# A change to a kernel

A Trainium2 kernel in raw Bass. Each change is traced through the code before it is run; then its result is given, and at the end why.

## The inputs

From the reference program:

~~~python
D_MODEL = 1024
BATCH = 1
SEQ = 256
DEPTH = 2
DEC_BATCH = 8
DEC_SEQ = 1
PAST_LEN = 2048
PAGE_SIZE = 128
HEAD_DIM = 64
D_A = 3 * D_MODEL // 8
D_B = D_MODEL // 4
D_C = D_MODEL - D_A - D_B
N_HEADS_B = D_B // HEAD_DIM
CONV_A = 3
CONV_C = 31
CHUNK = 128
D_IN = 3 * D_A + 2 * D_B + 2 * D_C
D_PLE = 256
D_FF = 11 * D_MODEL // 4
N_EXPERTS = 8
TOP_K = 2
D_EXPERT = 2 * D_MODEL
N_DENSE = (DEPTH + 1) // 2
N_MOE = DEPTH // 2
EPS = 1e-6
kernel_name = 'hybrid_conv_chunkmlp_conformer_decoder_step'
_drawn_inputs = setup_inputs
def setup_inputs(seed: int = 0) -> dict:
    key = jax.random.key(seed)
    ks = iter(jax.random.split(key, 40))
    f32 = jnp.float32
    def nrm(shape, scale):
        return jax.random.normal(next(ks), shape, f32) * scale
    def gain(shape):
        return 1.0 + nrm(shape, 0.05)
    return {
        'x_prompt': nrm((BATCH, SEQ, D_MODEL), 1.0),
        'x_sample': nrm((DEC_BATCH, DEC_SEQ, D_MODEL), 1.0),
        'state_conv_a': nrm((DEPTH, DEC_BATCH, CONV_A - 1, D_A), 1.0),
        'state_conv_c': nrm((DEPTH, DEC_BATCH, CONV_C - 1, D_C), 1.0),
        'p_prompt': nrm((DEPTH, BATCH, SEQ, D_PLE), 1.0),
        'p_sample': nrm((DEPTH, DEC_BATCH, DEC_SEQ, D_PLE), 1.0),
        'g_mix': gain((DEPTH, D_MODEL)),
        'w_in': nrm((DEPTH, D_MODEL, D_IN), D_MODEL ** -0.5),
        'w_conv_a': nrm((DEPTH, CONV_A, D_A), CONV_A ** -0.5),
        'w_s': nrm((DEPTH, N_HEADS_B, CHUNK, CHUNK), CHUNK ** -0.5),
        'b_s': 1.0 + nrm((DEPTH, N_HEADS_B, CHUNK), 0.1),
        'g_ln_b': gain((DEPTH, D_B)),
        'b_ln_b': nrm((DEPTH, D_B), 0.02),
        'w_conv_c': nrm((DEPTH, CONV_C, D_C), CONV_C ** -0.5),
        'b_conv_c': nrm((DEPTH, D_C), 0.02),
        'g_ln_c': gain((DEPTH, D_C)),
        'b_ln_c': nrm((DEPTH, D_C), 0.02),
        'g_out': gain((DEPTH, D_MODEL)),
        'w_o': nrm((DEPTH, D_MODEL, D_MODEL), D_MODEL ** -0.5),
        'g_ffn': gain((DEPTH, D_MODEL)),
        'w_ff_gate': nrm((N_DENSE, D_MODEL, D_FF), D_MODEL ** -0.5),
        'w_ff_up': nrm((N_DENSE, D_MODEL, D_FF), D_MODEL ** -0.5),
        'w_ff_down': nrm((N_DENSE, D_FF, D_MODEL), D_FF ** -0.5),
        'w_router': nrm((N_MOE, D_MODEL, N_EXPERTS), D_MODEL ** -0.5),
        'w_ex_gate': nrm((N_MOE, N_EXPERTS, D_MODEL, D_EXPERT), D_MODEL ** -0.5),
        'w_ex_up': nrm((N_MOE, N_EXPERTS, D_MODEL, D_EXPERT), D_MODEL ** -0.5),
        'w_ex_down': nrm((N_MOE, N_EXPERTS, D_EXPERT, D_MODEL), D_EXPERT ** -0.5),
        'g_ple': gain((DEPTH, D_MODEL)),
        'w_ple_gate': nrm((DEPTH, D_MODEL, D_MODEL), D_MODEL ** -0.5),
        'w_ple_proj': nrm((DEPTH, D_PLE, D_MODEL), D_PLE ** -0.5),
        'g_final': gain((D_MODEL,)),
    }
def setup_inputs(seed=0):
    import zlib
    import numpy as np
    out = dict(_drawn_inputs(seed))
    spreads = {}
    factors = {'b_ln_b': 2.878, 'b_ln_c': 2.879, 'g_ple': 5.619}
    for name, (base, spread) in spreads.items():
        noise = np.random.default_rng([zlib.crc32(name.encode()), seed]).standard_normal(out[name].shape)
        drawn = base * np.exp(spread * noise) if base else spread * noise
        out[name] = __import__('jax').numpy.asarray(drawn.astype(out[name].dtype))
    for name, factor in factors.items():
        out[name] = (out[name] * factor).astype(out[name].dtype)
    return out
~~~

## The kernel

This version passes the check below. Parts that the changes do not touch are left out, as marked.

~~~python
from contextlib import ExitStack, nullcontext
import concourse.bass as bass
from concourse import mybir
F32 = mybir.dt.float32
F32R = mybir.dt.float32r
I32 = mybir.dt.int32
ALU = mybir.AluOpType
ACT = mybir.ActivationFunctionType
AX_X = mybir.AxisListType.X
P = 128
D_MODEL, SEQ, DEPTH, NB = 1024, 256, 2, 8
HEAD = 64
D_A, D_B = 3 * D_MODEL // 8, D_MODEL // 4
D_C = D_MODEL - D_A - D_B
TAPS_A, TAPS_C = 3, 31
D_PLE, D_FF, N_EXP, D_EXP = 256, 11 * D_MODEL // 4, 8, 2 * D_MODEL
EPS = 1e-6
T = SEQ + NB
KD = D_MODEL // P
CA, CB, CC = D_A // P, D_B // P, D_C // P
NHEAD = D_B // HEAD
CHUNKS = SEQ // P
KF, KE, KP = D_FF // P, D_EXP // P, D_PLE // P
# ... lines 24 to 30 left out
PRE_MOE = (2 * (KD * (3 * CA + 2 * CB + 2 * CC) + KP * KD + KD * KD) + 3 * KF * KD + KD * KD) // WBLOCKS
# ... lines 32 to 59 left out
GROUPS = (range(CA), range(CA, CA + CB), range(CA + CB, KD))
ROW_ORDER = [k for g in GROUP_ORDER for k in GROUPS[g]]
LAST_BANKS = (2, 4, 3, 5, 6, 7, 0, 1)
assert UNIT_SLOTS % RING == 0 and PRE_MOE % RING == 0 and UNIT_Q % SPLITS == 0 and KF % 2 == 0
PAR = {}
_at = 0
for _name, _n in (("g_mix", KD), ("g_ln_b", CB), ("b_ln_b", CB), ("b_conv_c", CC), ("g_ln_c", CC),
                  ("b_ln_c", CC), ("g_out", KD), ("g_ffn", KD), ("g_ple", KD), ("g_final", KD),
                  ("w_conv_a", CA * TAPS_A), ("w_conv_c", CC * TAPS_C), ("b_s", CB * P), ("w00", CB),
# ... lines 69 to 72 left out
NST_A, NST_C = CA * NB * (TAPS_A - 1), CC * NB * (TAPS_C - 1)
N_ZC, N_ZAB = 2 * CC, 3 * CA + 2 * CB
BASE = []
_at = 0
for _l in range(DEPTH):
    _b = {}
    for _name, _n in (("zc", N_ZC), ("zab", N_ZAB), ("pp", KD), ("wo", KD),
# ... lines 80 to 83 left out
    BASE.append(_b)
BANKS = 4
_k = {"zc": KD, "zab": KD, "pp": KP, "wo": KD, "ff": KD, "down": KH, "ff2": KD, "down2": KH, "ple": KD}
NEED = []
_t = 0
for _b in BASE:
    _ends = sorted((v, n) for n, v in _b.items())
    for _i, (_v, _n) in enumerate(_ends):
        _stop = _ends[_i + 1][0] if _i + 1 < len(_ends) else _v + KD
        for _c in range(_v, _stop):
            _t += _k[_n]
            NEED.append(-(-_t // QBLOCKS))
DENSE_Q = PRE_MOE * QUARTERS
# ... lines 97 to 103 stand in the diff
SPLIT_Q = [q for q in range(DENSE_Q) if not in_fp32(q)]
SPLIT_AT = -len(SPLIT_Q) % SPLITS
def splits(q):
    return sum(s < q for s in SPLIT_Q)
def dense_quarters(chunk):
    return splits(min(NEED[chunk] + AHEAD, DENSE_Q))
def tail_quarters(k):
    return min(k + 1 + AHEAD, TAIL_SLOTS * QUARTERS)
def build(nc, wstream, x_in, p_in, par_in, state_in, y_out, a_prompt, a_sample, c_prompt, c_sample, v_sample):
    xn_rows = nc.dram_tensor("xn_rows", [T, ROW], F32, kind="Internal").ap()
    y_rows = nc.dram_tensor("y_rows", [1 + UNITS * CAP, D_MODEL], F32, kind="Internal").ap()
    with ExitStack() as ctx:
        def sb(name, shape, dt=F32):
            return ctx.enter_context(nc.sbuf_tensor(name, shape, dt))
        def sem(name):
            return ctx.enter_context(nc.semaphore(name))
# ... lines 120 to 130 left out
        sq = sb("sq", [P, KD, T])
        pp = sb("pp", [P, KD, T])
# ... lines 133 to 135 left out
        sta = sb("sta", [P, CA, NB, TAPS_A - 1])
        stc = sb("stc", [P, CC, NB, TAPS_C - 1])
        xa = sb("xa", [P, CA, NB, TAPS_A])
        xc = sb("xc", [P, CC, NB, TAPS_C])
        apad = sb("apad", [P, CA, TAPS_A - 1 + SEQ])
        cpad = sb("cpad", [P, CC, TAPS_C - 1 + SEQ])
# ... lines 142 to 149 left out
        before = sb("before", [P, P])
        ident = sb("ident", [P, P])
        eps = sb("eps", [P, 1])
        iota = sb("iota", [P, CAP])
        lt8 = sb("lt8", [P, N_EXP, N_EXP])
        cv = sb("cv", [P, CC, T])
        lnb = sb("lnb", [P, CB, T])
        small = sb("small", [P, 1024])
        ycat = work[:, 0:KD * T].rearrange("p (c t) -> p c t", t=T)
        zb = work[:, KD * T:(KD + 2 * CB) * T].rearrange("p (c t) -> p c t", t=T)
        ntok = [work[:, KD * T:KD * T + ROW], gz_tile[:, :, :].rearrange("p c t -> p (c t)")[:, 0:ROW], work[:, 0:ROW]]
        sq_row = sq[:, :, :].rearrange("p c t -> p (c t)")
        g_rows = [t[:, i, :] for t in (pe_in, sig, up, lnb) for i in range(2)]
        onehot = cv[:, :, :].rearrange("p c t -> p (c t)")[:, 0:TT * CAP].rearrange("p (j t) -> p j t", t=CAP)
# ... lines 164 to 190 left out
        assert _s[0] >= 2 * T
# ... lines 192 to 199 left out
        warm = cut(2)
# ... lines 201 to 206 left out
        assert _s[0] <= 1024
# ... lines 208 to 211 left out
        def cols(l, name):
            o, n = PAR[name]
            return par[:, l, o:o + n]
        consts = sem("consts_ready")
        loaded = [sem(f"layer_inputs_loaded_{l}") for l in range(DEPTH)]
        par_loaded = [sem(f"parameters_loaded_{l}") for l in range(DEPTH)]
        x_loaded = [sem(f"x_loaded_{i}") for i in range(2)]
        first_quarter = sem("first_quarter_landed")
        landed = [sem(f"slot_landed_{i}") for i in range(RING)]
        tail_landed = sem("second_tail_slot_landed")
        dense = {n: sem(f"{n}_dense") for n in ("hi", "lo", "used")}
        tail = {n: sem(f"{n}_tail") for n in ("hi", "lo", "used")}
        acc_ready = sem("acc_ready")
        acc_evac = sem("acc_evacuated")
        dve_step = sem("dve_step")
        stored = sem("stored")
        flag_ready = sem("flag_ready")
        sq_sum = sem("squares_summed")
        y_gained, y_pool, y_out_stored = (sem(n) for n in ("y_gained", "y_products_by_gpsimd", "y_out_stored"))
# ... lines 231 to 236 stand in the diff
            "mean", "centred", "squared", "variance", "root_v", "scaled", "ln_b", "vt", "vtok", "mixed",
            "y_c", "y_a", "y_b", "ys_sq", "y_ms", "y_root", "y_normed", "sq_ffn",
            "gh_ple", "sq_ple", "sig_ple", "tails", "w_sT")} for l in range(DEPTH)]
        L[0].update({n: sem(n) for n in ("gh_ffn", "silu", "hid_f32", "hid_hi", "hid", "hid2")})
        L[1].update({n: sem(n) for n in ("y_fin_sq", "y_fin_h")})
        F = {n: sem(n) for n in ("ms_fin", "root_fin", "y_fin", "normed", "turned", "ntok", "logits",
                                 "exp_in", "exp_out", "member", "ranks", "xn_stored", "row_ids",
                                 "cleared", "logits_t", "logits_copied", "roots_turned", "row_scales", "first_scales")}
        pair_landed = sem("pair_rows_landed")
        F.update({n: sem(n) for n in ("early_turned", "early_added", "spread", "last_y", "sums_turned", "h_added", "hi_ple")})
        M = {n: sem(f"{n}_moe") for n in (
            "hi", "lo", "used", "onehot", "indexed", "slot_tok", "rows_landed", "rows_turned", "xg_hi", "xg_lo",
# ... lines 249 to 254 stand in the diff
            for i in range(2):
                c = slice(i * KD // 2, (i + 1) * KD // 2)
                sp.dma_start(h[:, c, :], x_in[:, c, :]).then_inc(x_loaded[i], 16)
            def layer_inputs(l):
                sp.dma_start(sta[:, :, :, :], state_in[l, :, 0:NST_A].rearrange(
                    "p (c b k) -> p c b k", c=CA, b=NB)).then_inc(loaded[l], 16)
                sp.dma_start(stc[:, :, :, :], state_in[l, :, NST_A:NST_A + NST_C].rearrange(
                    "p (c b k) -> p c b k", c=CC, b=NB)).then_inc(loaded[l], 16)
# ... lines 263 to 274 left out
            def wait_consumed(slot):
                qs = range(slot * QUARTERS, (slot + 1) * QUARTERS)
                whole = [q for q in qs if in_fp32(q)]
                if whole:
                    sp.wait_ge(acc_ready, sum(n <= whole[-1] + 1 for n in NEED))
# ... lines 280 to 287 left out
            sp.wait_ge(acc_ready, BASE[0]["pp"] + KD)
            sp.wait_ge(L[0]["glu"], 2 * CC)
# ... lines 290 to 323 left out
            for c in range(0, KD, 4):
# ... lines 325 to 327 left out
                sp.dma_start(y_out[:, c:c + 4, :], ycat[:, c:c + 4, :]).then_inc(y_out_stored, 16)
            sp.wait_ge(y_out_stored, 2 * 16)
        @block.gpsimd
        def _(pool):
            for d, t in ones.items():
                pool.memset(t[:, :], 1.0 / d).then_inc(consts, 1)
            pool.memset(eps[:, :], EPS).then_inc(consts, 1)
# ... lines 335 to 339 left out
            pool.memset(cpad[:, :, 0:TAPS_C - 1], 0.0).then_inc(consts, 1)
# ... lines 341 to 353 left out
            for l in range(DEPTH):
# ... lines 355 to 359 left out
                pool.wait_ge(S["glu"], 2 * CC)
                pool.dma_start(c_prompt[l], cpad[:, :, SEQ:SEQ + TAPS_C - 1]).then_inc(stored, 16)
                pool.dma_start(c_sample[l], xc[:, :, :, :]).then_inc(stored, 16)
                pool.wait_ge(S["ln_b"], CB)
                pool.dma_start(v_sample[l], lnb[:, :, SEQ:T]).then_inc(stored, 16)
                pool.wait_ge(S["y_a"], 1)
                pool.dma_start(a_prompt[l], apad[:, :, SEQ:SEQ + TAPS_A - 1]).then_inc(stored, 16)
# ... lines 367 to 394 left out
            def sum_rows(ids, units, landed_before):
                for i in range(2):
                    if i:
                        pool.wait_ge(pair_landed, landed_before + 16 * TT)
                    for j in range(TT):
                        pool.indirect_dma_start(out=y_sum[j][0:TOKS[j], :], out_offset=None,
                                                in_=y_rows[0:1 + units * CAP, :],
                                                in_offset=bass.IndirectOffsetOnAxis(ap=ids[0:TOKS[j], i, j:j + 1], axis=0),
                                                compute_op=ALU.add if i else ALU.bypass).then_inc(pair_landed, 16)
# ... lines 404 to 422 left out
            for k in range(KD - Y_POOL, KD):
                pool.tensor_tensor(ycat[:, k, :], ycat[:, k, :], rstd[:, :], ALU.mult).then_inc(y_pool, 1)
# ... lines 425 to 477 left out
        def experts(pe, S, first, end):
# ... lines 479 to 520 left out
            with nullcontext(first) if last_unit else pe.Fori(first, end) as u:
                for q in range(UNIT_Q):
# ... lines 523 to 534 left out
                    for i in range(2):
                        cols_ = slice(i * 512, (i + 1) * 512)
                        if q < DOWN_Q0:
                            k, last = 2 * (r % 4) + i, KD - 1
                            out, xh, xl = bank[2 * (n % 2) + r // 4], xg_hi[:, k, :], xg_lo[:, k, :]
                        else:
                            k, last = q - DOWN_Q0, KE - 1
# ... lines 542 to 564 left out
        def _(pe):
# ... lines 566 to 568 left out
            def project_fp32(first_chunk, n_chunks, rows, waits=None, order=None):
                for i in range(n_chunks):
                    c = first_chunk + i
                    if c >= BANKS:
                        pe.wait_ge(acc_evac, c - BANKS + 1)
# ... lines 574 to 590 left out
            def project(first_chunk, n_chunks, hi, lo, waits=None, S=dense, after=None, waited=0):
                for i in range(n_chunks):
                    c = first_chunk + i
                    if c >= BANKS:
                        pe.wait_ge(acc_evac, c - BANKS + 1)
# ... lines 596 to 640 left out
            for l in range(DEPTH):
# ... lines 642 to 648 left out
                def projected(first, end):
                    for c in range(first, end):
                        if c < SPLIT_FROM:
                            project_fp32(B["zab"] + c, 1, gz)
                        else:
                            project(B["zab"] + c, 1, *ghs, rows_lo if c == SPLIT_FROM else None, waited=KD * 2 * l)
# ... lines 655 to 754 left out
        def result_rows(act, u, half, y_ready=M["y_tok"]):
            act.wait_ge(M["down"], 2 * u + (half + 1))
            act.wait_ge(M["y_free"], u + 1)
            nc.scalar.activation(y_tok[:, half * 512:(half + 1) * 512], bank[6 + half][:, :],
                                 ACT.Copy, scale=out_scale).then_inc(y_ready, 1)
        def expert_functions(act, S, first, end):
            def high(u, q):
# ... lines 762 to 765 left out
                nc.scalar.activation(whi[:, q % SPLITS, :], quarter_at(q), ACT.Copy).then_inc(S["hi"], 1)
# ... lines 767 to 780 left out
            with nullcontext(first) if last_unit else act.Fori(first, end) as u:
                nc.scalar.activation(warm[:, 0:1], eps[:, :], ACT.Silu)
                for q in range(UNIT_Q):
                    n, r = divmod(q, GROUP_Q)
                    if r == 2 and 1 <= n <= NG:
                        act.wait_ge(S["turned"], NG * u + n)
                        nc.scalar.activation(hexp_hi[:, 4 * n - 4:4 * n, :].rearrange("p c t -> p (c t)"),
                                             bank[4][:, :], ACT.Copy).then_inc(S["hexp_hi"], 1)
# ... lines 789 to 791 left out
                    if q == 2:
# ... lines 793 to 796 left out
                        nc.scalar.activation(out_scale, x_rows[:, D_MODEL:ROW], ACT.Copy, scale=slot_gate[:, 0:1]).then_inc(
                            S["row_scale"], 1)
                    if r == 4 and n < NG:
# ... lines 800 to 804 left out
                        nc.scalar.activation(sg, bank[2 * (n % 2)][:, :], ACT.Silu, scale=row_scale).then_inc(
                            S["silu"], 1)
                    if last_unit and q == SPREAD_Q + 2:
                        act.wait_ge(F["early_turned"], 1)
                        nc.scalar.activation(spread, bank[5][:, 0:T], ACT.Copy).then_inc(F["spread"], 1)
# ... lines 810 to 818 left out
        def _(act):
            def root_of(src, dst, ready, signal):
                act.wait_ge(*ready)
                nc.scalar.activation(dst, src[:, 0:T], ACT.Sqrt, bias=eps[:, :]).then_inc(signal, 1)
            guesses = [0]
            def guess_of(src, dst, half, ready, signal):
                act.wait_ge(*ready)
                nc.scalar.activation(dst, src[:, 0:T], ACT.Abs_reciprocal_sqrt, bias=eps[:, :]).then_inc(guessed, 1)
                guesses[0] += 1
                act.wait_ge(guessed, guesses[0])
                nc.scalar.activation(half, dst, ACT.Square, scale=0.5 ** 0.5).then_inc(signal, 1)
            done_hi = [0]
            def high_upto(n, S=dense):
                for i in range(done_hi[0], n):
                    q = SPLIT_Q[i] if S is dense else (PRE_MOE + N_EXP * UNIT_SLOTS) * QUARTERS + i
                    s = q // QUARTERS
                    if S is not dense and q % QUARTERS == 0:
                        act.wait_ge(tail_landed, 16)
                    if S is dense and (q % QUARTERS == 0 or in_fp32(q - 1)):
                        act.wait_ge(landed[s % RING], 16 * (s // RING + 1))
                    if i >= SPLITS:
                        act.wait_ge(S["used"], i - SPLITS + 2)
                    at = (i + SPLIT_AT if S is dense else i) % SPLITS
                    nc.scalar.activation(whi[:, at, :], quarter_at(q), ACT.Copy).then_inc(S["hi"], 1)
                done_hi[0] = max(done_hi[0], n)
            def embedding_rows(l, k):
                chunk = BASE[l]["pp"] + k
                act.wait_ge(acc_ready, chunk + 1)
                act.wait_ge(acc_evac, chunk)
                if k == 0:
                    act.wait_ge(L[l]["taps"], 1)
                nc.scalar.activation(pp[:, k, :], bank[chunk % BANKS][:, 0:T], ACT.Copy).then_inc(acc_evac, 1)
            def token_rows(j, half, b):
# ... lines 852 to 856 left out
                nc.scalar.activation(ntok[j][0:TOKS[j], half * 512:(half + 1) * 512], bank[b][0:TOKS[j], :],
                                     ACT.Copy).then_inc(F["ntok"], 1)
            def final_rows(k):
                nc.scalar.activation(ycat[:, k, :], h[:, k, :], ACT.Copy, scale=col(0, "g_final", k)).then_inc(y_gained, 1)
            act.wait_ge(consts, 17)
            nc.scalar.activation(warm[:, 0:1], eps[:, :], ACT.Abs_reciprocal_sqrt)
            for k in range(KD):
                if k % 4 == 0:
                    act.wait_ge(x_loaded[k // 4], 16)
                nc.scalar.activation(sq[:, k, :], h[:, k, :], ACT.Square).then_inc(L[0]["sq_mix"], 1)
            for l in range(DEPTH):
                S, B = L[l], BASE[l]
                def high_rows(first, end):
                    for k in range(first, end):
                        act.wait_ge(S["gh_mix"], k + 1)
                        nc.scalar.activation(gh_hi[:, k, :], gz[k], ACT.Copy).then_inc(rows_hi, 1)
# ... lines 873 to 877 left out
                act.wait_ge(loaded[l], 48)
                if l:
                    act.wait_ge(L[l - 1]["tails"], 1)
                nc.scalar.activation(xa[:, :, :, 0:TAPS_A - 1], sta[:, :, :, :], ACT.Copy).then_inc(states_copied, 1)
                nc.scalar.activation(xc[:, :, :, 0:TAPS_C - 1], stc[:, :, :, :], ACT.Copy).then_inc(states_copied, 1)
                for c in range(CC):
# ... lines 884 to 911 stand in the diff
                act.wait_ge(S["centred"], 2)
                nc.scalar.activation(sq[:, CA + CB:KD, :], cv[:, :, :], ACT.Square).then_inc(S["squared"], 1)
                guess_of(bank[5], root[:, :], rstd2[:, :], (S["variance"], 2), S["root_v"])
                nc.scalar.activation(warm[:, 0:1], eps[:, :], ACT.Silu)
                act.wait_ge(S["scaled"], 2)
                for c in range(CC):
                    nc.scalar.activation(ycat[:, CA + CB + c, :], cv[:, c, :], ACT.Silu, bias=col(l, "b_ln_c", c),
                                         scale=col(l, "g_ln_c", c)).then_inc(S["y_c"], 1)
                def square_rows(g, ready):
                    act.wait_ge(*ready)
                    c = slice(GROUPS[g][0], GROUPS[g][-1] + 1)
                    nc.scalar.activation(sq[:, c, :], ycat[:, c, :], ACT.Square).then_inc(S["ys_sq"], 1)
                def group_guess(i, guess, half):
                    guess_of(bank[GROUP_BANKS[GROUP_ORDER[i]]], guess, half, (S["y_ms"], i + 1), S["y_root"])
                square_rows(2, (S["y_c"], CC))
                nc.scalar.activation(warm[:, 0:1], eps[:, :], ACT.Abs_reciprocal_sqrt)
# ... lines 928 to 938 left out
                high_upto(dense_quarters(B["pp"] + KD - 1))
                for k in range(KD):
                    act.wait_ge(S["y_normed"], ROW_ORDER.index(k) + 1)
                    nc.scalar.activation(hid_hi[:, k, :], ycat[:, k, :], ACT.Copy).then_inc(rows_hi, 1)
                for k in range(KD):
                    high_upto(dense_quarters(B["wo"] + k))
                    q = k - (KD - AHEAD)
                    if l and q >= 0:
# ... lines 947 to 949 left out
                        nc.scalar.activation(whi[:, q, :], quarter_at(q), ACT.Copy).then_inc(M["hi"], 1)
                    act.wait_ge(acc_evac, B["wo"] + k + 1)
                    nc.scalar.activation(sq[:, k, :], h[:, k, :], ACT.Square).then_inc(S["sq_ffn"], 1)
                    if l and k == 2:
                        nc.scalar.activation(warm[:, 0:1], eps[:, :], ACT.Sqrt)
# ... lines 955 to 957 left out
                if l == 0:
                    guess_of(bank[4], root[:, :], rstd[:, :], (S["ms"], 2), S["root"])
                    for half, (ff, down, hid) in enumerate((("ff", "down", "hid"), ("ff2", "down2", "hid2"))):
                        for f in range(KH):
                            high_upto(dense_quarters(B[ff] + 2 * f))
                            act.wait_ge(acc_evac, B[ff] + 2 * f + 1)
# ... lines 964 to 967 left out
                            high_upto(dense_quarters(B[ff] + 2 * f + 1))
                            act.wait_ge(S["hid_f32"], n + 1)
                            if half and f == 0:
                                act.wait_ge(acc_evac, B["down"] + KD)
                            nc.scalar.activation(hid_hi[:, f, :], zb[:, 2 + n % 2, :], ACT.Copy).then_inc(S["hid_hi"], 1)
                        for k in range(KD):
                            high_upto(dense_quarters(B[down] + k))
                            if half:
                                act.wait_ge(acc_evac, B[down] + k + 1)
                                nc.scalar.activation(sq[:, k, :], h[:, k, :], ACT.Square).then_inc(S["sq_ple"], 1)
                else:
# ... lines 979 to 983 left out
                    nc.scalar.activation(warm[:, 1:2], eps[:, :], ACT.Exp)
# ... lines 985 to 997 left out
                    for _ in range(AHEAD):
                        act.nop().then_inc(tail["hi"], 1)
                    done_hi[0] = AHEAD
                    for k in range(KD):
                        act.wait_ge(F["h_added"], k + 1)
                        nc.scalar.activation(gh_hi[:, k, :], h[:, k, :], ACT.Copy, scale=col(l, "g_ple", k)).then_inc(
                            F["hi_ple"], 1)
                        nc.scalar.activation(sq[:, k, :], h[:, k, :], ACT.Square).then_inc(S["sq_ple"], 1)
# ... lines 1006 to 1008 left out
                for k in range(KD):
# ... lines 1010 to 1013 left out
                    act.wait_ge(acc_evac, B["ple"] + k + 1)
# ... lines 1015 to 1017 left out
                    if k:
                        act.wait_ge(made, k)
                        nc.scalar.activation(sq[:, k - 1, :], h[:, k - 1, :], ACT.Square).then_inc(done, 1)
# ... lines 1021 to 1023 left out
                nc.scalar.activation(sq[:, KD - 1, :], h[:, KD - 1, :], ACT.Square).then_inc(done, 1)
# ... lines 1025 to 1127 left out
        def expert_rows(dve, link, S, first, end):
# ... lines 1129 to 1160 left out
            with nullcontext(first) if last_unit else dve.Fori(first, end) as u:
                for q in range(UNIT_Q):
# ... lines 1163 to 1179 left out
                    if last_unit:
                        if q == IDS_Q:
                            early_rows(link)
                        for half in range(2):
                            if q == EARLY_Q[half] + 1:
                                for b in range(4):
                                    k = half * 4 + b
                                    dve.wait_ge(F["early_turned"], k + 2)
                                    v.tensor_tensor(h[:, k, :], h[:, k, :], bank[b][:, 0:T], ALU.add).then_inc(
# ... lines 1189 to 1194 left out
        def _(dve):
            steps = [0]
            def link(ins):
                steps[0] += 1
                ins.then_inc(dve_step, 1)
                dve.wait_ge(dve_step, steps[0])
            def tick(ins):
                steps[0] += 1
                ins.then_inc(dve_step, 1)
# ... lines 1204 to 1218 left out
            def sum_square(ready, k):
                if 1 <= k < KD - 1:
# ... lines 1221 to 1224 left out
                    nc.vector.tensor_tensor(sq[:, 0, :], sq[:, 0, :], sq[:, k, :], ALU.add).then_inc(sq_sum, 1)
            def mix_gain(l, k):
                nc.vector.tensor_scalar(gz[k], h[:, k, :], col(l, "g_mix", k), None, ALU.mult).then_inc(L[l]["gh_mix"], 1)
            def reciprocal_root(ready, src, dst=rstd[:, :], guess=root[:, :]):
                dve.wait_ge(*ready)
                link(nc.vector.scalar_tensor_tensor(dst, src[:, 0:T], EPS, dst, ALU.add, ALU.mult))
                link(nc.vector.scalar_tensor_tensor(dst, dst, 1.5, guess, ALU.subtract, ALU.mult, reverse0=True))
            def evacuate(chunk, dst, scale=rstd):
# ... lines 1233 to 1235 left out
                nc.vector.tensor_tensor(dst, bank[chunk % BANKS][:, 0:T], scale[:, :], ALU.mult).then_inc(acc_evac, 1)
            def add_to_h(chunk, k):
                low_upto(splits(NEED[chunk]))
                dve.wait_ge(acc_ready, chunk + 1)
                nc.vector.tensor_tensor(h[:, k, :], h[:, k, :], bank[chunk % BANKS][:, 0:T], ALU.add).then_inc(acc_evac, 1)
                dve.wait_ge(acc_evac, chunk + 1)
# ... lines 1242 to 1247 left out
            for l in range(DEPTH):
# ... lines 1249 to 1251 left out
                    for k in range(first, end):
                        dve.wait_ge(rows_hi, KD * 2 * l + k + 1)
                        nc.vector.tensor_tensor(gh_lo[:, k, :], gz[k], gh_hi[:, k, :].bitcast(F32),
                                                ALU.subtract).then_inc(rows_lo, 1)
                low_rows(0, ROWS_FIRST[l])
                reciprocal_root((S["root"], 1), bank[4])
# ... lines 1258 to 1268 stand in the diff
                        k, newest[0] = taps_done[c], c
                        taps_done[c] += 1
                        src, dst = cpad[:, c, k:k + SEQ], cv[:, c, 0:SEQ]
                        if k == 0:
                            last[c] = tick(nc.vector.tensor_scalar(dst, src, wc[:, c, 0:1], col(l, "b_conv_c", c),
                                                                   ALU.mult, ALU.add))
                        else:
                            dve.wait_ge(dve_step, last[c])
                            last[c] = tick(nc.vector.scalar_tensor_tensor(dst, src, wc[:, c, k:k + 1], dst,
                                                                          ALU.mult, ALU.add))
                for c in range(CC):
                    evacuate(B["zc"] + 2 * c, pp[:, 2 * c, :])
                    if c == 0:
                        dve.wait_ge(states_copied, 2 * l + 2)
                    some_taps(6 if c else 0, c)
                    evacuate(B["zc"] + 2 * c + 1, pp[:, 2 * c + 1, :])
                    some_taps(2 if c else 0, c)
                    dve.wait_ge(S["sigmoid_zc"], c + 1)
                    dve.wait_ge(acc_evac, B["zc"] + 2 * c + 1)
                    nc.vector.tensor_tensor(cpad[:, c, TAPS_C - 1:], pp[:, 2 * c, 0:SEQ], sig[:, c % 2, 0:SEQ],
                                            ALU.mult).then_inc(S["glu"], 1)
                    nc.vector.tensor_tensor(xc[:, c, :, TAPS_C - 1], pp[:, 2 * c, SEQ:T], sig[:, c % 2, SEQ:T],
                                            ALU.mult).then_inc(S["glu"], 1)
# ... lines 1292 to 1297 stand in the diff
                    w = wc.unsqueeze(2).to_broadcast([P, CC, NB, TAPS_C])
                    for c in range(CC):
                        i = nc.vector.tensor_tensor(pv[:, c], xc[:, c], w[:, c], ALU.mult)
                    link(i)
# ... lines 1302 to 1313 stand in the diff
                    [P, CB, T]), ALU.subtract).then_inc(S["centred"], 1)
                wa = cols(l, "w_conv_a").rearrange("p (c k) -> p c k", k=TAPS_A)
                at = B["zab"] + 2 * CB
# ... lines 1317 to 1329 stand in the diff
                        reciprocal_root((S["root_v"], 1), bank[5], rstd2[:, :])
                        dve.wait_ge(S["centred"], 1)
                        nc.vector.tensor_tensor(lnb[:, :, :], lnb[:, :, :], rstd2[:, :].unsqueeze(1).to_broadcast(
                            [P, CB, T]), ALU.mult).then_inc(S["scaled"], 1)
                        low_upto(dense_quarters(at + 1))
                def mix_a(c):
                    evacuate(at + 2 * CA + c, ycat[:, c, :])
                    for k in range(TAPS_A):
                        src, dst = apad[:, c, k:k + SEQ], up[:, 0, 0:SEQ]
                        link(nc.vector.tensor_scalar(dst, src, wa[:, c, 0:1], None, ALU.mult) if k == 0 else
                             nc.vector.scalar_tensor_tensor(dst, src, wa[:, c, k:k + 1], dst, ALU.mult, ALU.add))
                    pv = prod[:, 0:NB * TAPS_A].rearrange("p (b k) -> p b k", k=TAPS_A)
                    link(nc.vector.tensor_tensor(pv, xa[:, c], wa[:, c, :].unsqueeze(1).to_broadcast([P, NB, TAPS_A]),
                                                 ALU.mult))
                    link(nc.vector.tensor_reduce(up[:, 0, SEQ:T], pv, AX_X, ALU.add))
                    dve.wait_ge(acc_evac, at + 2 * CA + c + 1)
                    i = nc.vector.tensor_tensor(ycat[:, c, :], ycat[:, c, :], up[:, 0, :], ALU.mult)
                    if c == CA - 1:
                        i.then_inc(S["y_a"], 1)
# ... lines 1349 to 1355 stand in the diff
                nc.vector.tensor_tensor(cv[:, :, :], cv[:, :, :], bank[4][:, 0:T].unsqueeze(1).to_broadcast([P, CC, T]),
                                        ALU.subtract).then_inc(S["centred"], 1)
                mix_a(1)
                reciprocal_root((S["root_v"], 2), bank[5], rstd2[:, :])
                dve.wait_ge(S["centred"], 2)
                nc.vector.tensor_tensor(cv[:, :, :], cv[:, :, :], rstd2[:, :].unsqueeze(1).to_broadcast([P, CC, T]),
# ... lines 1362 to 1365 left out
                bs = cols(l, "b_s").rearrange("p (c t) -> p c t", t=P)
                for t in range(CHUNKS):
                    for j in range(2):
                        rows = slice(HEAD * j, HEAD * (j + 1))
                        src = bank[6 + t][rows, :].rearrange("p (c j t) -> p j c t", j=2, t=P)[:, j]
                        nc.vector.tensor_tensor(ycat[rows, CA:CA + CB, t * P:(t + 1) * P], src, bs[rows], ALU.add)
                for c in range(CB):
                    i = nc.vector.tensor_scalar(ycat[:, CA + c, SEQ:T], lnb[:, c, SEQ:T], col(l, "w00", c),
                                                bs[:, c, 0:1], ALU.mult, ALU.add)
                link(i)
                dve.wait_ge(S["gelu"], 2 * CB)
                nc.vector.tensor_tensor(ycat[:, CA:CA + CB, :], ycat[:, CA:CA + CB, :], zb[:, CB:2 * CB, :],
                                        ALU.mult).then_inc(S["y_b"], 1)
                dve.wait_ge(S["y_c"], CC)
                dve.wait_ge(S["y_a"], 1)
                dve.wait_ge(S["y_b"], 1)
                def normed_rows(i, dst, guess):
                    g = GROUP_ORDER[i]
                    reciprocal_root((S["y_root"], i + 1), bank[GROUP_BANKS[g]], dst, guess)
                    for c in GROUPS[g]:
                        nc.vector.scalar_tensor_tensor(ycat[:, c, :], ycat[:, c, :], col(l, "g_out", c), dst,
# ... lines 1387 to 1390 left out
                dve.wait_ge(acc_evac, B["wo"])
                for k in range(KD):
                    dve.wait_ge(rows_hi, KD * (2 * l + 1) + k + 1)
                    nc.vector.tensor_tensor(hid_lo[:, k, :], ycat[:, k, :], hid_hi[:, k, :].bitcast(F32),
                                            ALU.subtract).then_inc(rows_lo, 1)
                dve.wait_ge(acc_evac, B["wo"])
                for k in range(KD):
# ... lines 1398 to 1411 left out
                    low_upto(dense_quarters(B["wo"] + k))
                if l == 0:
                    reciprocal_root((S["root"], 2), bank[4])
                if l == 0:
                    def hidden_low(n):
                        dve.wait_ge(S["hid_hi"], n + 1)
                        f = n % KH
                        nc.vector.tensor_tensor(hid_lo[:, f, :], zb[:, 2 + n % 2, :], hid_hi[:, f, :].bitcast(F32),
                                                ALU.subtract).then_inc(S["hid2" if n >= KH else "hid"], 1)
                    for half, (ff, down) in enumerate((("ff", "down"), ("ff2", "down2"))):
                        for f in range(KH):
# ... lines 1423 to 1428 left out
                            low_upto(dense_quarters(B[ff] + 2 * f))
                            evacuate(B[ff] + 2 * f + 1, zb[:, n % 2, :])
                            dve.wait_ge(acc_evac, B[ff] + 2 * f + 2)
                            dve.wait_ge(S["silu"], n + 1)
                            nc.vector.tensor_tensor(zb[:, 2 + n % 2, :], zb[:, n % 2, :], sig[:, n % 2, :],
                                                    ALU.mult).then_inc(S["hid_f32"], 1)
                            if f < KH - 1:
                                low_upto(dense_quarters(B[ff] + 2 * f + 1))
                        hidden_low(half * KH + KH - 1)
                        low_upto(dense_quarters(B[ff] + KF - 1))
# ... lines 1439 to 1444 left out
                else:
# ... lines 1446 to 1452 left out
                    def sum_and_split(turned):
# ... lines 1454 to 1460 left out
                        for k in range(KD):
                            dve.wait_ge(F["sums_turned"], turned + KD if turned else k + 1)
                            nc.vector.tensor_tensor(h[:, k, :], h[:, k, :], bank[LAST_BANKS[k]][:, 0:T],
                                                    ALU.add).then_inc(F["h_added"], 1)
# ... lines 1465 to 1491 left out
                for k in range(KD):
# ... lines 1493 to 1507 left out
                    else:
                        nc.vector.tensor_tensor(h[:, k, :], h[:, k, :], pp[:, k, :], ALU.add).then_inc(S["y_fin_h"], 1)
# ... lines 1510 to 1512 left out
            for k in range(KD - Y_POOL):
                nc.vector.tensor_tensor(ycat[:, k, :], ycat[:, k, :], rstd[:, :], ALU.mult).then_inc(F["y_fin"], 1)
# ... lines 1515 to 1600 left out
~~~

## The check

Each version is built for the chip and then run in the instruction-level simulator with its race detector on. The run must end, and the outputs must be finite and agree with the reference within bounds. A version can fail by a data race, a semaphore race, a deadlock, NaN or inf, wrong values, a read of memory that it has not written, or a refusal by the build. The simulator fills memory that was never written with NaN and refuses most reads of bytes that still belong to an earlier tile.

## Change 1, to the kernel above

~~~diff
--- before.py
+++ after.py
@@ -97,7 +97,9 @@
 WO_FP32 = 3
 FP32_Q = [N_ZC + N_ZAB + KP * KD // QBLOCKS + WO_FP32] * DEPTH
 FP32_FROM = [NEED[_b["zc"]] - 1 for _b in BASE]
-SPLIT_FROM = 9
+SPLIT_FROM = 7
+PAIRS = 9
+ALONE = TAPS_C - 2 * PAIRS
 EARLY_SPLIT = [NEED[_b["zab"] + _c] - 1 for _b in BASE for _c in range(SPLIT_FROM, N_ZAB)]
 def in_fp32(q):
     return q not in EARLY_SPLIT and any(0 <= q - a < n for a, n in zip(FP32_FROM, FP32_Q))
@@ -231,6 +233,8 @@
         late_step = sem("overflow_step")
         rows_hi, rows_lo = sem("high_parts_of_rows"), sem("low_parts_of_rows")
         states_copied = sem("states_copied")
+        paired = sem("tap_products_paired")
+        products_made, products_added = sem("tap_products_made"), sem("tap_products_added")
         guessed = sem("reciprocal_root_guessed")
         L = [{n: sem(f"{n}_{l}") for n in (
             "gh_mix", "sq_mix", "ms", "root", "sigmoid_zc", "glu", "gelu", "taps",
@@ -249,6 +253,7 @@
             "gate", "up", "silu", "htok", "turned", "hexp_hi", "hexp_lo", "down", "y_tok", "y_stored", "y_free", "moves", "first_scale", "row_scale")}
         def quarter_at(q):
             return ring[:, q // QUARTERS % RING, q % QUARTERS * (QBLOCKS * P):(q % QUARTERS + 1) * (QBLOCKS * P)]
+        products = [[sq[:, 2 + 3 * i:5 + 3 * i, 0:SEQ] for i in range(2)], [pp[:, 3 * i:3 + 3 * i, 0:SEQ] for i in range(2)]]
         block = ctx.enter_context(nc.Block())
         @block.sync
         def _(sp):
@@ -884,28 +889,37 @@
                     high_upto(dense_quarters(B["zc"] + 2 * c + 1))
                     act.wait_ge(acc_evac, B["zc"] + 2 * c + 2)
                     nc.scalar.activation(sig[:, c % 2, :], pp[:, 2 * c + 1, :], ACT.Sigmoid).then_inc(S["sigmoid_zc"], 1)
-                    if c == 0:
-                        continue
-                    if c == 1:
-                        act.wait_ge(S["glu"], 2)
-                for c in range(CB):
-                    high_upto(dense_quarters(B["zab"] + c))
+                nc.scalar.activation(warm[:, 0:1], eps[:, :], ACT.Gelu_apprx_tanh)
+                wc = cols(l, "w_conv_c").rearrange("p (c k) -> p c k", k=TAPS_C)
+                def tap_products(m):
+                    if m == 0:
+                        act.wait_ge(S["glu"], 2 * CC)
+                    if m >= 2:
+                        act.wait_ge(products_added, PAIRS * l + m - 1)
+                    for i in range(2):
+                        k = ALONE + 2 * m + i
+                        for c in range(CC):
+                            nc.scalar.activation(products[m % 2][i][:, c, :], cpad[:, c, k:k + SEQ], ACT.Copy,
+                                                 scale=wc[:, c, k:k + 1]).then_inc(products_made, 1)
+                for c in range(2 * CB):
+                    tap_products(c)
                     act.wait_ge(acc_evac, B["zab"] + c + 1)
                     nc.scalar.activation(zb[:, c, :], ycat[:, c, :], ACT.Gelu_apprx_tanh).then_inc(S["gelu"], 1)
-                for c in range(CB, 2 * CB):
-                    high_upto(dense_quarters(B["zab"] + c))
-                    act.wait_ge(acc_evac, B["zab"] + c + 1)
-                    nc.scalar.activation(zb[:, c, :], ycat[:, c, :], ACT.Gelu_apprx_tanh).then_inc(S["gelu"], 1)
+                tap_products(4)
                 high_upto(dense_quarters(B["zab"] + 2 * CB + 1))
                 act.wait_ge(S["centred"], 1)
                 nc.scalar.activation(sq[:, 0:CB, :], lnb[:, :, :], ACT.Square).then_inc(S["squared"], 1)
+                tap_products(5)
                 guess_of(bank[5], root[:, :], rstd2[:, :], (S["variance"], 1), S["root_v"])
+                tap_products(6)
                 act.wait_ge(S["scaled"], 1)
                 for c in range(CB):
                     nc.scalar.activation(lnb[:, c, :], lnb[:, c, :], ACT.Identity, bias=col(l, "b_ln_b", c),
                                          scale=col(l, "g_ln_b", c)).then_inc(S["ln_b"], 1)
                 for c in range(2 * CB + 2, N_ZAB):
                     high_upto(dense_quarters(B["zab"] + c))
+                    if c < 2 * CB + 4:
+                        tap_products(c + 1)
                 act.wait_ge(S["vt"], 1)
                 nc.scalar.activation(vtok[:, :, :].rearrange("p j d -> p (j d)"), bank[5][:, :], ACT.Copy).then_inc(
                     S["vtok"], 1)
@@ -1258,11 +1272,31 @@
                 low_rows(ROWS_FIRST[l], KD)
                 wc = cols(l, "w_conv_c").rearrange("p (c k) -> p c k", k=TAPS_C)
                 last = [0] * CC
+                pair_steps = []
+                for m in range(PAIRS):
+                    pair_steps.append(("pair", m))
+                    if m:
+                        pair_steps.append(("sum", m - 1))
+                pair_steps.append(("sum", PAIRS - 1))
+                def tap_pairs(n):
+                    for _ in range(n):
+                        kind, m = pair_steps.pop(0)
+                        a, b = products[m % 2]
+                        if kind == "pair":
+                            dve.wait_ge(products_made, 2 * CC * (PAIRS * l + m + 1))
+                            nc.vector.tensor_tensor(a, a, b, ALU.add).then_inc(paired, 1)
+                        else:
+                            dve.wait_ge(paired, PAIRS * l + m + 1)
+                            if m:
+                                dve.wait_ge(products_added, PAIRS * l + m)
+                            else:
+                                dve.wait_ge(dve_step, max(last))
+                            nc.vector.tensor_tensor(cv[:, :, 0:SEQ], cv[:, :, 0:SEQ], a, ALU.add).then_inc(products_added, 1)
                 taps_done = [0] * CC
                 newest = [None]
                 def some_taps(n, chunks=CC):
                     for _ in range(n):
-                        open_chunks = [c for c in range(chunks) if taps_done[c] < TAPS_C]
+                        open_chunks = [c for c in range(chunks) if taps_done[c] < ALONE]
                         if not open_chunks:
                             return
                         c = min(open_chunks, key=lambda c: (c == newest[0], taps_done[c]))
@@ -1292,6 +1326,7 @@
                     dve.wait_ge(S["glu"], 2 * c + 2)
                     some_taps(4, c + 1)
                 dve.wait_ge(S["glu"], 2 * CC)
+                some_taps(2)
                 def sample_taps():
                     pv = pp[:, :, :].rearrange("p c t -> p (c t)")[:, 0:CC * NB * TAPS_C].rearrange(
                         "p (c b k) -> p c b k", c=CC, k=TAPS_C)
@@ -1302,12 +1337,15 @@
                     for c in range(CC):
                         i = nc.vector.tensor_reduce(cv[:, c, SEQ:T], pv[:, c], AX_X, ALU.add)
                     link(i)
-                    dve.wait_ge(dve_step, max(last))
+                    dve.wait_ge(products_added, PAIRS * (l + 1))
                     nc.vector.tensor_tensor(cv[:, :, SEQ:T], cv[:, :, SEQ:T], cols(l, "b_conv_c").unsqueeze(
                         2).to_broadcast([P, CC, NB]), ALU.add).then_inc(S["taps"], 1)
                 for c in range(2 * CB):
                     evacuate(B["zab"] + c, ycat[:, c, :])
-                    some_taps(8)
+                    if c == 0:
+                        some_taps(4)
+                    tap_pairs(2 if c else 1)
+                    some_taps(CC * ALONE if c == 1 else 0)
                 dve.wait_ge(S["mean"], 1)
                 dve.wait_ge(S["gelu"], CB)
                 nc.vector.tensor_tensor(lnb[:, :, :], zb[:, 0:CB, :], bank[5][:, 0:T].unsqueeze(1).to_broadcast(
@@ -1317,13 +1355,13 @@
                 dve.wait_ge(S["gelu"], 2 * CB)
                 for c in range(CA):
                     evacuate(at + 2 * c, pp[:, 6, :])
-                    some_taps(4 if c else 7)
+                    tap_pairs(2)
                     low_upto(dense_quarters(at + 2 * c))
                     evacuate(at + 2 * c + 1, pp[:, 7, :])
                     dve.wait_ge(acc_evac, at + 2 * c + 2)
                     nc.vector.tensor_tensor(apad[:, c, TAPS_A - 1:], pp[:, 6, 0:SEQ], pp[:, 7, 0:SEQ], ALU.mult)
                     link(nc.vector.tensor_tensor(xa[:, c, :, TAPS_A - 1], pp[:, 6, SEQ:T], pp[:, 7, SEQ:T], ALU.mult))
-                    some_taps(4 if c else 5)
+                    tap_pairs(1 if c == CA - 1 else 2)
                     if c:
                         low_upto(dense_quarters(at + 2 * c + 1))
                     if c == 0:
@@ -1349,7 +1387,7 @@
                     else:
                         link(i)
                     low_upto(dense_quarters(at + 2 * CA + c))
-                some_taps(TAPS_C * CC)
+                assert not pair_steps and taps_done == [ALONE] * CC
                 sample_taps()
                 mix_a(0)
                 dve.wait_ge(S["mean"], 2)
~~~

### Trace

1. The diff, in order.
   - Constants: `SPLIT_FROM` 9→7; `PAIRS = 9`, `ALONE = 31 - 18 = 13`. This moves `EARLY_SPLIT` and `SPLIT_Q`.
   - New semaphores `paired`, `products_made`, `products_added`.
   - `products`: two buffers, sq[2:5]/sq[5:8] and pp[0:3]/pp[3:6], 256 columns each.
   - ACT: the `S["glu"]` wait inside the sigmoid loop and the `high_upto` calls for zab+0..3 go; nine `tap_products` calls arrive.
   - DVE: `tap_pairs`; `some_taps` stops at 13 taps per chunk; one more `some_taps(2)`.
   - `sample_taps` waits `products_added` instead of `dve_step`.
   - The zab loop and the CA loop swap `some_taps` for `tap_pairs`, and an assert replaces the final `some_taps`.

2. Constants. CA=3, CB=2, CC=3, N_ZC=6, N_ZAB=13. zab chunks 7 to 12 now take the split path. `projected` and `EARLY_SPLIT` both use `SPLIT_FROM`, so path and quarters agree. `SPLIT_AT` is computed from the new length. zab+0..6 remain fp32 and need no high part, and `high_upto(dense_quarters(B["zab"] + 2 * CB + 1))` resumes at zab+5, with zab+6 onward in the later loop. The interior of `project` and of `low_upto` is left out.

3. Removed wait. Does the sigmoid for c=2 overwrite sig[:,0] while DVE still reads it for c=0? ACT waits `acc_evac >= zc+6`. That increment comes from the DVE evacuation for c=2, which DVE issues after `dve.wait_ge(S["glu"], 2 * c + 2)` with c=0, so glu 2 has been met. The order is carried transitively through `acc_evac`.

4. Product buffers. `tap_products(0)` waits `glu >= 6`. By then DVE has used every pp value and sigmoid result, and the layer's root, which depends on sq, has long been taken. For m=2, `products_added >= 9l + 1` says that sum 0 has read buffer 0; for m=8, `9l + 7` says sum 6 has. The other half was read by `pair` m-2, and sum m-2 waits on that pair through `paired`. pp[6], pp[7] and sq[0:2], used meanwhile by the CA loop and by `squared`, lie outside the products. Writers and readers across the two engines are ordered.

5. Counts. Each m makes 2·3 = 6 increments, and DVE waits `6 * (9l + m + 1)`: 6 for m=0, 30 for m=4, 54 for m=8 in layer 0. ACT calls are m=0..3 in the gelu loop, then 4, 5, 6, then c=6 and c=7 give 7 and 8: nine calls. `pair_steps` has 18 entries; the zab loop pops 1+2+2+2 = 7 and the CA loop pops 4+4+3 = 11. The list ends empty.

6. Can ACT and DVE block each other? tap 1 follows the gelu of zab+0, which needs only the evacuation that DVE makes before pair 0. tap 2 needs sum 0, issued in DVE's c=1 trip. tap 4 needs sum 2, issued in the c=3 trip. tap 5 follows `centred` 1, which DVE issues before the CA loop, and needs sum 3, the second pop there. tap 7 needs `scaled` 1, issued in an earlier trip than pair 7, and sum 5. No cycle shows in the printed lines.

7. How many single taps are done before each sum? `some_taps` picks the chunk that is not the newest with the fewest taps.
   - zc c=0: `some_taps(4, 1)` gives [4,0,0].
   - c=1: 6 and 2 on chunk 0 give [12,0,0]; `some_taps(4, 2)` picks chunks 1, 0, 1, 1 and gives [13,3,0].
   - c=2: 6 and 2 on chunk 1 give [13,11,0]; `some_taps(4, 3)` picks 2, 1, 2, 1 and gives [13,13,2].
   - `some_taps(2)` gives [13,13,4].
   - zab c=0: `some_taps(4)` gives [13,13,8]; then `tap_pairs(1)` pops pair 0.
   - zab c=1: `tap_pairs(2)` pops pair 1 and sum 0; only then does `some_taps(CC * ALONE)` run the five remaining taps of chunk 2.

8. Is sum 0 ordered with those five taps? Sum 0 waits `dve.wait_ge(dve_step, max(last))`, which covers the taps so far, then writes `cv[:, :, 0:SEQ]` with `.then_inc(products_added, 1)`. The next Vector instruction is tap k=8 of chunk 2. Its only wait is `dve.wait_ge(dve_step, last[c])`, and last[2] is the tick of tap k=7, which sum 0 had already waited for. Sum 0 does not step `dve_step`. The tap reads and writes `cv[:, 2, 0:SEQ]`, the bytes sum 0 has just written, and nothing waits on `products_added` between them. The Trainium skill, on the Vector engine, states that the drain after every op does not make a same-engine read-after-write safe, and neighbouring instructions were measured reading stale data. This read is unordered.

9. Does the reverse direction hold? Sum 1, in trip c=2, waits `paired` and `products_added >= 9l + 1`, not `dve_step`. It reads cv[:,2] written by tap k=12, whose tick is newer than anything sum 1 waits for. The evacuation of zab+2 and pair 2 stand between. Pair 2's `paired` increment is later on DVE than tap 12 and sum 1 waits for it, so this direction is probably covered by in-order completion. The gap of step 8 has no such later increment.

10. The remaining places. `sample_taps` waits `products_added >= 9(l+1)` before touching cv's sample columns, and its pp scratch follows the last DVE reads of pp. `S["taps"]` therefore comes after all sums. In layer 1 the cpad rewrite follows DVE's `products_made` waits, so ACT's reads are over. ACT `Copy` with a [P,1] `scale` and three-dimensional DVE adds in SBUF are ordinary operands.

11. Weighing. Counts, buffers and cross-engine order close. Step 8 stands on every schedule, because the program order of DVE is fixed: an in-place tap on chunk 2 follows sum 0 over the same bytes with only an already met wait. The forecast is a data race reported on cv, in layer 0, at the zab c=1 trip.

Verdict before the run: it fails with a data race (chance of passing: 5 in 100).

### Result

The version failed with a data race.

~~~text
RaceCondition: Single-core race (core 0)
READ(cv) without proper synchronization with prior op WRITE(cv) which is DVE instruction #69, but this READ is only synchronized with DVE instructions through #66.
Prior Instruction I-7587 : DVE TensorTensor wait:S[dve_step]>=36 out=[dt.float32@cv_set:[[792, 128], [264, 3], [1, 256]]] in=[dt.float32@cv_set:[[792, 128], [264, 3], [1, 256]], dt.float32@sq_set+528:[[2112, 128], [264, 3], [1, 256]]] op=AluOpType.add  update:S[tap_products_added]++1
Current Instruction I-7589 : DVE TensorScalarPtr wait:S[dve_step]>=36 out=[dt.float32@cv_set+528:[[792, 128], [1, 256]]] in=[dt.float32@cpad_set+580:[[858, 128], [1, 256]], dt.float32@par_set+132:[[1978, 128], [1, 1]], dt.float32@cv_set+528:[[792, 128], [1, 256]]] op0=AluOpType.mult reverse0=False op1=AluOpType.add reverse1=False apply_transpose=False is_tensor_scalar_addr=False is_scalar_tensor_tensor=True is_tensor_tensor_scan=False negate_second_output=False  update:S[dve_step]++1
~~~

## Trying a fix

Step 8 found this: DVE write #69 is sum 0, and the current instruction is the tap on chunk 2 waiting only for `dve_step` 36, hence coverage through #66. The repair must finish the taps before sum 0; its `max(last)` wait then covers them, including step 9's reverse direction.

~~~diff
--- before.py
+++ after.py
@@ -1345,6 +1345,6 @@
                     if c == 0:
                         some_taps(4)
+                    some_taps(CC * ALONE if c == 1 else 0)
                     tap_pairs(2 if c else 1)
-                    some_taps(CC * ALONE if c == 1 else 0)
                 dve.wait_ge(S["mean"], 1)
                 dve.wait_ge(S["gelu"], CB)
~~~

The five remaining taps of chunk 2 now precede pair 1 and sum 0, so `max(last)` names the final tap and no tap follows a sum. Counts, both asserts' inputs and the order of pops stay the same, and ACT's product 2 still needs only sum 0 of that trip. The remaining risk is a fault hidden behind this race, likeliest in the split path that begins at chunk 7, whose lines are partly left out. Chance of passing: 85 in 100.

The patched version passed the check.

The pass confirms the patch: it cures the fault, though the patched version was not run on a chip. It gives up issuing sum 0 ahead of chunk 2's last five taps; the change's paired sums stay. "hence coverage through #66" is false: 36 is the tap before pair 0, and #66 fits pair 0, covered through `paired`. "both asserts' inputs" names two asserts; the change adds one, with two terms. "The repair must finish the taps before sum 0" is too strong: the five taps could instead have waited on `products_added` for sum 0, with sum 1 waiting on `dve_step` for the last tap.

## Why change 1 failed

The deciding rule comes from the message and the Trainium skill's Vector engine page: program order does not make a same-engine read-after-write safe. Before the change, each tap stepped `dve_step` and the next tap on its chunk waited `last[c]`.

Harm on a chip is unclear: the page measured staleness in about the last 32 bf16 columns of the previous write, while this tap starts 256 columns before the write's end.

The trace in hindsight. The trace's verdict was right. Steps 7 and 8 decided it: the counts [13,13,8] and an in-place tap after sum 0 behind a wait already met.

Step 9 is false: "Pair 2's `paired` increment is later on DVE than tap 12 and sum 1 waits for it". Sum 1 waits `paired >= PAIRS * l + 2`, which pair 1 meets, and pair 1 precedes tap 12; pair 2 makes it 3. No printed wait therefore covers tap k=12 before sum 1 reads cv; lines of `evacuate` are left out. The patched version closes this too, since sum 0 waits for every tap and sum 1 waits for sum 0.

Step 10 is false where it says that `sample_taps` waits `products_added >= 9(l+1)` "before touching cv's sample columns". The `tensor_reduce` into `cv[:, c, SEQ:T]` comes before that wait, and only the bias add that signals `S["taps"]` comes after it. This does no harm, because the sums write columns `0:SEQ` alone.

The patched version leaves the buffers, counts and cross-engine waits of steps 3 to 6 unchanged, so the simulator accepts them.

To carry over. When an in-place accumulation on the Vector engine is split between two semaphores, check at every switch from one kind of step to the other that an explicit drain stands between them or that a wait before the later step covers the earlier one, by the earlier step's own increment or by one that is ordered after it. Match each wait value to the exact increment that meets it.
